# A change to a kernel

A Trainium2 kernel in raw Bass. Each change is traced through the code before it is run; then its result is given, and at the end why.

## The inputs

From the reference program:

~~~python
D_MODEL = 1024
BATCH = 1
SEQ = 256
DEPTH = 2
N_MIXERS = 2
EPS = 1e-6
ML_H = 4
ML_DV = 2 * D_MODEL // ML_H
ML_DQK = ML_DV // 2
ML_QK = ML_H * ML_DQK
ML_V = ML_H * ML_DV
ML_PROJ = 2 * ML_QK + 2 * ML_V + 2 * ML_H
ML_CHUNK = 64
CONV_K = 4
DA_DH = 64
DA_DV = 2 * DA_DH
DA_H = D_MODEL // DA_DV
DA_QK = DA_H * 2 * DA_DH
DA_PROJ = 2 * DA_QK + DA_H * DA_DV
DA_EPS = 1e-5
Q_BLOCK = 128
N_GROUPS = 4
EXPERTS_PER_GROUP = 8
N_EXPERTS = N_GROUPS * EXPERTS_PER_GROUP
TOP_K_IN_GROUP = 2
D_EXPERT = D_MODEL // 4
TOK_BLOCK = 128
kernel_name = 'hybrid_mlstm_diffattn_hmoe'
_drawn_inputs = setup_inputs
def setup_inputs(seed: int = 0) -> dict:
    key = jax.random.key(seed)
    ks = jax.random.split(key, 32)
    n_a = (DEPTH + 1) // 2
    n_b = DEPTH // 2
    D = D_MODEL
    def nrm(k, shape, scale):
        return jax.random.normal(k, shape, jnp.float32) * scale
    return {
        'x': nrm(ks[0], (BATCH, SEQ, D), 1.0),
        'norm_mix': 1.0 + nrm(ks[1], (DEPTH, D), 0.01),
        'norm_ffn': 1.0 + nrm(ks[2], (DEPTH, D), 0.01),
        'ml_w_in': nrm(ks[3], (n_a, D, ML_PROJ), D ** -0.5),
        'ml_conv': nrm(ks[4], (n_a, CONV_K, 2 * ML_QK), 0.5),
        'ml_b_i': nrm(ks[5], (n_a, ML_H), 0.1),
        'ml_b_f': jnp.linspace(3.0, 6.0, ML_H)[None, :] + nrm(ks[6], (n_a, ML_H), 0.01),
        'ml_norm': 1.0 + nrm(ks[7], (n_a, ML_V), 0.01),
        'ml_w_out': nrm(ks[8], (n_a, ML_V, D), ML_V ** -0.5),
        'da_w_in': nrm(ks[9], (n_b, D, DA_PROJ), D ** -0.5),
        'da_lq1': nrm(ks[10], (n_b, DA_DH), 0.1),
        'da_lk1': nrm(ks[11], (n_b, DA_DH), 0.1),
        'da_lq2': nrm(ks[12], (n_b, DA_DH), 0.1),
        'da_lk2': nrm(ks[13], (n_b, DA_DH), 0.1),
        'da_norm': 1.0 + nrm(ks[14], (n_b, DA_DV), 0.01),
        'da_w_out': nrm(ks[15], (n_b, DA_H * DA_DV, D), (DA_H * DA_DV) ** -0.5),
        'moe_w_group': nrm(ks[16], (DEPTH, D, N_GROUPS), D ** -0.5),
        'moe_b_group': nrm(ks[17], (DEPTH, N_GROUPS), 0.01),
        'moe_w_expert': nrm(ks[18], (DEPTH, D, N_EXPERTS), D ** -0.5),
        'moe_b_expert': nrm(ks[19], (DEPTH, N_EXPERTS), 0.01),
        'moe_w_gu': nrm(ks[20], (DEPTH, N_EXPERTS, D, 2 * D_EXPERT), D ** -0.5),
        'moe_w_down': nrm(ks[21], (DEPTH, N_EXPERTS, D_EXPERT, D), D_EXPERT ** -0.5),
        'final_norm': 1.0 + nrm(ks[22], (D,), 0.01),
    }
def setup_inputs(seed=0):
    import zlib
    import numpy as np
    out = dict(_drawn_inputs(seed))
    spreads = {}
    factors = {'ml_b_i': 64.0,
     'ml_norm': 12.755,
     'da_lq1': 6.59,
     'da_norm': 31.059,
     'moe_b_group': 26.403,
     'moe_b_expert': 10.792,
     'final_norm': 30.831,
     'norm_ffn': 6.371}
    for name, (base, spread) in spreads.items():
        noise = np.random.default_rng([zlib.crc32(name.encode()), seed]).standard_normal(out[name].shape)
        drawn = base * np.exp(spread * noise) if base else spread * noise
        out[name] = __import__('jax').numpy.asarray(drawn.astype(out[name].dtype))
    for name, factor in factors.items():
        out[name] = (out[name] * factor).astype(out[name].dtype)
    return out
~~~

## The kernel

This version passes the check below. Parts that the changes do not touch are left out, as marked.

~~~python
import math
from contextlib import ExitStack
import concourse.bass as bass
from concourse import mybir
F32 = mybir.dt.float32
F32R = mybir.dt.float32r
BF16 = mybir.dt.bfloat16
I32 = mybir.dt.int32
ALU = mybir.AluOpType
ACT = mybir.ActivationFunctionType
AX_X = mybir.AxisListType.X
P = 128
D = 1024
T = 256
NT = T // P
DC = D // P
EPS = 1e-6
HM = 4
DQK = 256
DV = 512
QC = 2 * HM * DQK // P
# ... lines 22 to 24 left out
HA = 8
DH = 64
DVA = 128
DA_EPS = 1e-5
# ... lines 29 to 31 left out
F = D // 4
LOGITS = G + E
BIG = 1e30
LAMBDA_INIT = 0.8 - 0.6 * math.exp(-0.3 * 1)
UNIT = 2048
RING = 12
CH = 512
# ... lines 39 to 44 stand in the diff
UE = 3
U_ML_IN = 24
U_ML_OUT = 8
U_MOE = UE * E
U_DA_IN = 12
U_DA_OUT = 4
U0_ML_OUT = U_ML_IN
U0_MOE0 = U0_ML_OUT + U_ML_OUT
U0_DA_IN = U0_MOE0 + U_MOE
U0_DA_OUT = U0_DA_IN + U_DA_IN
U0_MOE1 = U0_DA_OUT + U_DA_OUT
U_ALL = U0_MOE1 + U_MOE
SPLIT0 = {"ml_in": 0, "ml_out": U_ML_IN}
SPLIT0["da_in"] = U_ML_IN + U_ML_OUT
SPLIT0["da_out"] = SPLIT0["da_in"] + U_DA_IN
# ... lines 60 to 64 left out
N_COL = sum(hi - lo for _, _, lo, hi in COL_RUNS)
def column(wide, base, rank):
    at = 0
    for w, b, lo, hi in COL_RUNS:
        if (w, b) == (wide, base) and lo <= rank < hi:
            return at + rank - lo
        at += hi - lo
# ... lines 72 to 82 left out
PARTS = []
# ... lines 84 to 93 left out
C_MLN = TAPS * QC
C_DAN = C_MLN + VC
N_COLS = C_DAN + 1
def program(nc, x, norm_mix, norm_ffn, ml_w_in, ml_conv, ml_b_i, ml_b_f, ml_norm, ml_w_out,
# ... lines 98 to 100 left out
    with ExitStack() as ctx:
        def sb(name, shape, dt=F32):
            return ctx.enter_context(nc.sbuf_tensor(name, shape, dt))
        def sem(name):
            return ctx.enter_context(nc.semaphore(name))
        ring = sb("ring", [P, RING, UNIT])
        xres = sb("xres", [P, NT, D])
        xTh = sb("xTh", [P, DC, T], F32R)
        xTl = sb("xTl", [P, DC, T], F32R)
        wh = sb("wh", [P, BUFS, CH], F32R)
        wl = sb("wl", [P, BUFS, CH], F32R)
        big = sb("big", [P, 12 * 1024])
        qkT = big[:, 0:QC * T].rearrange("p (c t) -> p c t", c=QC)
        v_sb = big[:, 4096:8192].rearrange("p (i v) -> p i v", i=NT)
        og = big[:, 8192:12288].rearrange("p (i v) -> p i v", i=NT)
        vA = big[:, 4096:6144].rearrange("p (i v) -> p i v", i=NT)
        Xs = big[:, 0:DC * XS].rearrange("p (c s) -> p c s", c=DC)
        xn = big[:, 6144:8192].rearrange("p (i d) -> p i d", i=NT)
        w_row = big[:, 8192:8192 + XS].rearrange("p (o s) -> p o s", o=1)
        pos_row = big[:, 8960:8960 + 2 * T].rearrange("p (k t) -> p k t", k=2)
        hit_w = big[:, 9728:10752].rearrange("p (i s) -> p i s", i=NT)
        hit_t = big[:, 10752:11264]
        xw = big[:, 11264:12288].rearrange("p (b c s) -> p b c s", b=2, c=DC)
        wk = sb("wk", [P, 2304])
# ... lines 125 to 130 stand in the diff
        sg_sb = wk[:, 768:1024].rearrange("p (b f) -> p b f", b=2)
        lgT = wk[0:LOGITS, 1536:1536 + T]
        gr = wk[0:HM, 0:8 * T].rearrange("h (r t) -> h r t", t=T)
        hitT = sb("hitT", [P, 2, T], F32R)
        rel = sb("rel", [P, N_COL])
        rank_of = sb("rank_of", [E, N_COL])
        pick = sb("pick", [E, N_COL])
# ... lines 138 to 142 left out
        conv_u = sb("conv_u", [P, 2, T])
        iota = conv_u[:, :, :].rearrange("p b t -> p (b t)")
        lam_in = wk[:, 0:4 * DH].rearrange("p (n k) -> p n k", n=4)
        lam_x = wk[:, 4 * DH:6 * DH].rearrange("p (n k) -> p n k", n=2)
        ident = sb("ident", [P, P])
        neg_ts = sb("neg_ts", [P, P])
        ident_b = sb("ident_b", [P, P], BF16)
        neg_qk = sb("neg_qk", [P, P], BF16)
        att_r = sb("att_r", [P, HA, 4])
        ones = sb("ones", [P, P])
        earlier = sb("earlier", [P, P])
# ... lines 154 to 176 left out
        st = sb("st", [P, 64])
# ... lines 178 to 182 left out
        ps = ctx.enter_context(nc.psum_tensor("ps", [P, 8, 512], F32))
        unit_loaded = [sem(f"unit_loaded{i}") for i in range(RING)]
        h_made = sem("h_made")
        l_made = sem("l_made")
        chunk_used = sem("chunk_used")
# ... lines 188 to 256 left out
        qk_ready = sem("qk_ready")
        vo_read = sem("vo_read")
# ... lines 259 to 264 left out
        hms = sem("hms")
        hroot = sem("hroot")
# ... lines 267 to 277 left out
        lam_p = sem("lam_p")
        lam_e = sem("lam_e")
        asc_mm = sem("asc_mm")
        asc_max = sem("asc_max")
        aex = sem("aex")
        aw_ready = sem("aw_ready")
        aw_T = sem("aw_T")
# ... lines 285 to 290 stand in the diff
        wm_in = ml_w_in[0].rearrange("(p c) n -> p c n", c=DC)
        wd_in = da_w_in[0].rearrange("(p c) n -> p c n", c=DC)
        wm_out = ml_w_out[0].rearrange("(c p) n -> p c n", p=P)
        wd_out = da_w_out[0].rearrange("(c p) n -> p c n", p=P)
        def unit(u):
            return ring[:, u % RING, :]
        def unit_is_there(eng, u):
            eng.wait_ge(unit_loaded[u % RING], 16 * (u // RING + 1))
        block = ctx.enter_context(nc.Block())
        MIX = [("ml_in", 0, U_ML_IN), ("ml_out", U0_ML_OUT, U_ML_OUT), ("da_in", U0_DA_IN, U_DA_IN), ("da_out", U0_DA_OUT, U_DA_OUT)]
        def slot_free(sp, u):
# ... lines 302 to 304 left out
            for stage, u0, n in MIX:
                if u0 <= old < u0 + n:
                    sp.wait_ge(l_made, 4 * (SPLIT0[stage] + old - u0 + 1))
                    return
            layer = 0 if old < U0_DA_IN else 1
# ... lines 310 to 312 left out
        def _(sp):
            def load(u, src, shape):
                slot_free(sp, u)
                dst = unit(u).rearrange("p (c n) -> p c n", c=shape)
                sp.dma_start(dst, src).then_inc(unit_loaded[u % RING], 16)
            def load_in(u0, w, blocks):
                for nb in blocks:
                    for k in range(2):
                        load(u0 + 2 * nb + k, w[:, 4 * k:4 * k + 4, nb * CH:(nb + 1) * CH], 4)
# ... lines 322 to 324 left out
            def moe(layer):
# ... lines 326 to 329 left out
                for slot, rank in enumerate(slot_ranks()):
                    at = column(*((64, 0) if rank < 15 else (32, 0)), rank)
# ... lines 332 to 367 left out
        def _(pool):
# ... lines 369 to 373 left out
            def done(ins):
                steps[0] += 1
                ins.then_inc(pool_step, 1)
                pool.wait_ge(pool_step, steps[0])
# ... lines 378 to 400 left out
            at, made = 0, 1
# ... lines 402 to 420 left out
        def _(act):
            warmed = [0]
            def warm(func):
                if warmed[0]:
                    act.wait_ge(act_warm, warmed[0])
                nc.scalar.activation(warm_out[:], warm_in[:], func).then_inc(act_warm, 1)
                warmed[0] += 1
            def norm(n):
                if n:
                    warm(ACT.Sqrt)
                for i in range(NT):
# ... lines 432 to 435 left out
                    nc.scalar.activation(xn[:, i, :], xres[:, i, :], ACT.Square,
                                         accum_out=st[:, i:i + 1]).then_inc(squares, 1)
                    act.wait_ge(ms_ready, NT * n + i + 1)
                    nc.scalar.activation(st[:, 4 + i:5 + i], st[:, 2 + i:3 + i], ACT.Sqrt).then_inc(root_ready, 1)
            def evac_T(n, g_col):
                for c in range(DC):
                    act.wait_ge(xn_T, 4 * n + c // 2 + 1)
                    nc.scalar.mul(xTh[:, c, :], ps[:, 4 + c // 2, c % 2 * T:(c % 2 + 1) * T], g_col[:, c:c + 1]).then_inc(xh_ready, 1)
            def make_h(ch, c, src):
                if ch >= BUFS:
                    act.wait_ge(chunk_used, ch - (BUFS - 1))
                nc.scalar.copy(wh[:, c % BUFS, :], src).then_inc(h_made, 1)
            def first_h(u0, ch0, n=BUFS):
                unit_is_there(act, u0)
                for c in range(n):
                    make_h(ch0 + c, c, unit(u0)[:, c * CH:(c + 1) * CH])
            def output(u0, ch0, chunks, T0, n, g_cols):
                def pair(b):
                    act.wait_ge(y_T, T0 // 2 + b + 1)
                    for c in (2 * b, 2 * b + 1):
                        nc.scalar.mul(xTh[:, c % DC, :], ps[:, 4 + b % 4, c % 2 * T:(c % 2 + 1) * T], g_cols(c)).then_inc(yh_ready, 1)
# ... lines 457 to 464 left out
            def split_block(u0, ch0, nb, after, there=BUFS):
                for c in range(there if nb == 0 else 0, DC):
                    u = u0 + 2 * nb + c // 4
                    if c % 4 == 0:
                        unit_is_there(act, u)
                    make_h(ch0 + 8 * nb + c, c, unit(u)[:, c % 4 * CH:(c % 4 + 1) * CH])
                    if nb and c in AFTER:
                        after(nb - 1, AFTER.index(c))
# ... lines 473 to 478 left out
            def ml_after(nb, k):
                c = 4 * nb + k
                if nb < 4:
                    act.wait_ge(chunk_used, 8 * (nb + 1))
                    if c >= 2:
                        act.wait_ge(qk_ready, c - 1)
                    w = par[:, C_CONV + (TAPS - 1) * QC + c:C_CONV + (TAPS - 1) * QC + c + 1]
                    nc.scalar.mul(conv_u[:, c % 2, :], ps[:, c % 8, 0:T], w).then_inc(conv_tap, 1)
                if 0 < c <= QC:
                    act.wait_ge(conv_done, c)
                    nc.scalar.activation(qkT[:, c - 1, :], conv_u[:, (c - 1) % 2, :], ACT.Silu).then_inc(qk_ready, 1)
                if nb >= 4 and k % 2 == 0:
                    b, i = (nb - 4) % 4, k // 2
                    act.wait_ge(chunk_used, 8 * (nb + 1))
                    src = ps[:, (2 * b + i) % 8, :]
                    if nb < 8:
                        nc.scalar.copy(v_sb[:, i, b * DV:(b + 1) * DV], src).then_inc(vo_read, 1)
                    else:
                        nc.scalar.activation(og[:, i, b * DV:(b + 1) * DV], src, ACT.Sigmoid).then_inc(vo_read, 1)
            act.wait_ge(gates_mm, 1)
            for nb in range(12):
                split_block(0, 0, nb, ml_after, ML_FIRST)
                if nb == 4:
                    act.wait_ge(lam_p, 2)
                    nc.scalar.activation(lam_s[:, 2:4], lam_s[:, 0:2], ACT.Exp).then_inc(lam_e, 1)
                if nb == 6:
                    act.wait_ge(gate_pre, 1)
                    nc.scalar.activation(gr[:, 2, :], gr[:, 1, :], ACT.Exp, scale=-1.0).then_inc(act_step, 1)
                    act.wait_ge(act_step, 1)
                    nc.scalar.activation(gr[:, 3, :], gr[:, 2, :], ACT.Ln, bias=1.0).then_inc(gate_exp, 1)
                if nb == 8:
                    act.wait_ge(gate_rows, 1)
                    nc.scalar.activation(gr[:, 7, :], gr[:, 6, :], ACT.Exp, scale=-1.0).then_inc(gate_emt, 1)
            warm(ACT.Exp)
            act.wait_ge(gate_cols, 1)
            for h in range(HM):
                act.wait_ge(dm_ready, h + 1)
                nc.scalar.activation(wT[:, h, 0:256], wT[:, h, 0:256], ACT.Exp, bias=gc[:, 0, h:h + 1]).then_inc(wt_ready, 1)
                nc.scalar.activation(wT[:, h, 256:384], wT[:, h, 256:384], ACT.Exp, bias=gc[:, 1, h:h + 1]).then_inc(wt_ready, 1)
# ... lines 518 to 521 left out
            for h in range(HM):
                for i in range(NT):
# ... lines 524 to 527 left out
                    nc.scalar.activation(iota, ps[:, 4 + 2 * (h % 2) + i, :], ACT.Square, scale=st[:, 48 + k:49 + k],
                                         accum_out=st[:, 40 + k:41 + k]).then_inc(hsq, 1)
                if h == HM - 2:
                    act.wait_ge(hms, 1)
                    nc.scalar.activation(st[:, 16:22], st[:, 8:14], ACT.Sqrt).then_inc(hroot, 1)
            act.wait_ge(hms, 2)
            nc.scalar.activation(st[:, 22:24], st[:, 14:16], ACT.Sqrt).then_inc(hroot, 1)
            output(U0_ML_OUT, 4 * SPLIT0["ml_out"], VC, 0, 0, lambda c: par[:, C_MLN + c:C_MLN + c + 1])
            def experts(layer):
                n0 = layer * N_PART
                def window(n):
                    part = PARTS[n]
                    if n >= 2:
                        act.wait_ge(gu_mm, n0 + n - 1)
                    at = act.value_load(first_at[0:1, part.col:part.col + 1], min_val=0, max_val=XS - part.wide)
                    nc.scalar.copy(xw[:, n % 2, :, 0:part.wide], Xs[:, :, bass.ds(at, part.wide)]).then_inc(xw_ready, 1)
                def y_high(n):
                    part = PARTS[n]
                    act.wait_ge(y_mm, n0 + n + 1)
                    nc.scalar.copy(yh[:, 0:8 * part.wide], ps[:, 7, 0:8 * part.wide]).then_inc(yh_made, 1)
# ... lines 548 to 553 left out
                for n, part in enumerate(PARTS):
# ... lines 555 to 557 left out
                    nc.scalar.activation(sg_sb[:, n % 2, 0:2 * part.wide], ps[:, 4 + n % 2, 0:2 * part.wide], ACT.Silu).then_inc(sg_ready, 1)
# ... lines 559 to 563 left out
            def moe(layer):
# ... lines 565 to 567 left out
                warm(ACT.Exp)
                act.wait_ge(log_mm, layer + 1)
                nc.scalar.copy(lgT, ps[0:LOGITS, 0, 0:T]).then_inc(lgT_ready, 1)
                nc.scalar.copy(xnh, xn).then_inc(xnh_ready, 1)
                act.wait_ge(gneg, layer + 1)
                for i in range(NT):
                    nc.scalar.activation(rt[:, 0, i, 0:G], lg[:, i, 0:G], ACT.Exp, bias=st[:, 18 + i:19 + i],
                                         accum_out=st[:, 20 + i:21 + i]).then_inc(gsum, 1)
                act.wait_ge(ediff, layer + 1)
                nc.scalar.activation(st[:, 28:30], st[:, 26:28], ACT.Exp).then_inc(eexp, 1)
                warm(ACT.Silu)
                for c in range(0, DC, 2):
                    act.wait_ge(gath_mm, DC * layer + c + 1)
                    nc.scalar.mul(Xs[:, c, 0:NPOS], ps[:, c, :], g_ffn[:, layer, c:c + 1]).then_inc(xs_act, 1)
# ... lines 582 to 584 left out
            first_h(U0_DA_IN, 4 * SPLIT0["da_in"])
            evac_T(2, g_mix[:, 1, :])
            def da_after(nb, k):
                if nb < 4:
                    c = 4 * nb + k
                    act.wait_ge(chunk_used, 4 * SPLIT0["da_in"] + 8 * (nb + 1))
                    nc.scalar.copy(qkT[:, c, :], ps[:, c % 8, 0:T]).then_inc(qk_ready, 1)
                elif k % 2 == 0:
# ... lines 593 to 604 stand in the diff
                        k = 4 * b + 2 * i + c
# ... lines 606 to 636 stand in the diff
        @block.vector
        def _(dve):
            steps = [0]
            def done(ins):
                steps[0] += 1
                ins.then_inc(dve_step, 1)
                dve.wait_ge(dve_step, steps[0])
            def norm(n):
                for i in range(NT):
                    dve.wait_ge(squares, NT * n + i + 1)
                    nc.vector.tensor_scalar(st[:, 2 + i:3 + i], st[:, i:i + 1], 1.0 / D, EPS, ALU.mult, ALU.add).then_inc(ms_ready, 1)
                    dve.wait_ge(root_ready, NT * n + i + 1)
                    done(nc.vector.reciprocal(st[:, 6 + i:7 + i], st[:, 4 + i:5 + i]))
                    if n < 4:
                        nc.vector.tensor_scalar(xn[:, i, :], xres[:, i, :], st[:, 6 + i:7 + i], None, ALU.mult).then_inc(xn_ready, 1)
                    else:
                        dve.wait_ge(g_fin_loaded, 16)
                        nc.vector.scalar_tensor_tensor(out=xn[:, i, :], in0=xres[:, i, :], scalar=st[:, 6 + i:7 + i],
                                                       in1=ring[:, 0, 0:D], op0=ALU.mult, op1=ALU.mult).then_inc(out_ready, 1)
            def evac_T(n, g_col):
                for c in range(DC):
                    if c % 2 == 0:
                        dve.wait_ge(xh_ready, DC * n + c + 2)
                    nc.vector.scalar_tensor_tensor(out=xTl[:, c, :], in0=ps[:, 4 + c // 2, c % 2 * T:(c % 2 + 1) * T],
                                                   scalar=g_col[:, c:c + 1], in1=xTh[:, c, :].bitcast(F32),
                                                   op0=ALU.mult, op1=ALU.subtract).then_inc(xl_ready, 1)
            def make_l(ch, c, src):
                dve.wait_ge(h_made, ch + 1)
                b = c % BUFS
                nc.vector.tensor_tensor(wl[:, b, :], src, wh[:, b, :].bitcast(F32), ALU.subtract).then_inc(l_made, 1)
            def first_l(u0, ch0, n=BUFS):
                for c in range(n):
                    make_l(ch0 + c, c, unit(u0)[:, c * CH:(c + 1) * CH])
            def output(u0, ch0, chunks, T0, n, g_cols):
                def pair(b):
                    dve.wait_ge(yh_ready, T0 + 2 * b + 2)
                    for c in (2 * b, 2 * b + 1):
                        nc.vector.scalar_tensor_tensor(out=xTl[:, c % DC, :], in0=ps[:, 4 + b % 4, c % 2 * T:(c % 2 + 1) * T],
                                                       scalar=g_cols(c), in1=xTh[:, c % DC, :].bitcast(F32),
                                                       op0=ALU.mult, op1=ALU.subtract).then_inc(yl_ready, 1)
# ... lines 677 to 683 left out
            def split_block(u0, ch0, nb, after, there=BUFS):
                for c in range(there if nb == 0 else 0, DC):
                    make_l(ch0 + 8 * nb + c, c, unit(u0 + 2 * nb + c // 4)[:, c % 4 * CH:(c % 4 + 1) * CH])
                    if nb and c in AFTER:
                        after(nb - 1, AFTER.index(c))
# ... lines 689 to 691 left out
            def residual(n, signal, count):
                for i in range(NT):
                    for half in range(2):
                        dve.wait_ge(signal, count)
                        sl = xres[:, i, half * 512:(half + 1) * 512]
                        add = ps[:, 2 * i + half, :]
                        if signal is put_mm:
                            sl = sl.rearrange("p (q d) -> p q d", q=2)
                            add = ps[:, 2 * half:2 * half + 2, i * 256:(i + 1) * 256]
                        nc.vector.tensor_tensor(sl, sl, add, ALU.add).then_inc(res_done, 1)
# ... lines 702 to 711 left out
            nc.vector.tensor_copy(gT, ps[0:2 * HM, 7, 0:T]).then_inc(gates_copied, 1)
# ... lines 713 to 728 left out
            for nb in range(12):
                split_block(0, 0, nb, ml_after, ML_FIRST)
                if nb == 3:
                    dve.wait_ge(consts_loaded, CONSTS)
                    for n in range(2):
                        nc.vector.tensor_tensor_reduce(out=lam_x[:, n, :], in0=lam_in[:, 2 * n, :], in1=lam_in[:, 2 * n + 1, :],
                                                       scale=1.0, scalar=0.0, op0=ALU.mult, op1=ALU.add,
                                                       accum_out=lam_s[:, n:n + 1]).then_inc(lam_p, 1)
# ... lines 737 to 741 left out
                if nb == 6:
                    dve.wait_ge(gates_sel, 1)
                    nc.vector.tensor_scalar(gr[:, 0, :], ps[0:HM, 7, 0:T], b_i[:, 0:1], None, ALU.add).then_inc(gates_read, 1)
                    nc.vector.tensor_scalar(gr[:, 4, :], ps[0:HM, 7, T:2 * T], b_f[:, 0:1], None, ALU.add).then_inc(gates_read, 1)
# ... lines 746 to 748 left out
                if nb == 7:
# ... lines 750 to 757 left out
                    nc.vector.tensor_tensor(gr[:, 6, :], gr[:, 4, :], gr[:, 2, :], ALU.add).then_inc(gate_rows, 1)
# ... lines 759 to 762 left out
            for h in range(HM):
# ... lines 764 to 766 left out
                nc.vector.tensor_tensor(wT[:, h, T:T + P], R[:, P:T], neg_ts[:], ALU.add).then_inc(dm_ready, 1)
            def head_out(h):
                b = h % 2
                dve.wait_ge(pv_mm, h + 1)
                done(nc.vector.tensor_copy(st[:, 56:58], ps[:, b, 0:2]))
                done(nc.vector.scalar_tensor_tensor(out=st[:, 58:60], in0=st[:, 56:58], scalar=-1.0, in1=st[:, 56:58],
                                                    op0=ALU.mult, op1=ALU.max))
                done(nc.vector.tensor_tensor(st[:, 60:62], st[:, 58:60], gc[:, :, HM + h], ALU.max))
                done(nc.vector.reciprocal(st[:, 48 + 2 * h:50 + 2 * h], st[:, 60:62]))
                for i in range(NT):
                    sl = og[:, i, h * DV:(h + 1) * DV]
                    dve.wait_ge(vo_read, 8 + 2 * h + i + 1)
                    nc.vector.scalar_tensor_tensor(out=sl, in0=ps[:, 4 + 2 * b + i, :], scalar=st[:, 48 + 2 * h + i:49 + 2 * h + i], in1=sl,
                                                   op0=ALU.mult, op1=ALU.mult).then_inc(y_ready, 1)
            def head_rms(heads, k):
                lo, hi = 2 * heads[0], 2 * heads[-1] + 2
                dve.wait_ge(hsq, hi)
                nc.vector.tensor_scalar(st[:, 8 + lo:8 + hi], st[:, 40 + lo:40 + hi], 1.0 / DV, EPS, ALU.mult, ALU.add).then_inc(hms, 1)
                dve.wait_ge(hroot, k + 1)
# ... lines 786 to 790 left out
            for h in range(HM):
# ... lines 792 to 795 left out
                nc.vector.scalar_tensor_tensor(out=sT[:, h % 2, :], in0=ps[:, 2 + h % 2, 0:384], scalar=DQK ** -0.5,
                                               in1=wT[:, h, :], op0=ALU.mult, op1=ALU.mult).then_inc(s_ready, 1)
# ... lines 798 to 806 left out
            def experts(layer):
                n0 = layer * N_PART
                def a_turned(n):
                    part = PARTS[n]
                    at = dve.value_load(first_at[0:1, part.col:part.col + 1], min_val=0, max_val=XS - part.wide)
                    dve.wait_ge(a_T, n0 + n + 1)
                    nc.vector.tensor_tensor(aT[:, :, 0:part.wide], ps[:, 6, 0:2 * part.wide].rearrange("p (k s) -> p k s", k=2),
                                            w_row[:, :, bass.ds(at, part.wide)].to_broadcast([P, 2, part.wide]), ALU.mult).then_inc(aT_ready, 1)
                def put_rows(n):
                    part = PARTS[n]
# ... lines 817 to 820 left out
                    nc.vector.scalar_tensor_tensor(out=hitT[:, n % 2, :], in0=pos_row[:, 1, :], scalar=mine, in1=hitT[:, n % 2, :].bitcast(F32),
                                                   op0=ALU.is_equal, op1=ALU.add).then_inc(hitT_made, 1)
                def y_low(n):
                    part = PARTS[n]
# ... lines 825 to 827 left out
                for n, part in enumerate(PARTS):
# ... lines 829 to 834 left out
                    nc.vector.tensor_tensor(a_sb[:, n % 2, 0:2 * part.wide], sg_sb[:, n % 2, 0:2 * part.wide],
                                            ps[:, 4 + n % 2, 2 * part.wide:4 * part.wide], ALU.mult).then_inc(a_ready, 1)
# ... lines 837 to 841 left out
            def moe(layer):
# ... lines 843 to 851 left out
                nc.vector.tensor_scalar(st[:, 18:20], st[:, 16:18], -1.0, None, ALU.mult).then_inc(gneg, 1)
# ... lines 853 to 871 left out
                nc.vector.tensor_tensor(rt[:, 5, :, :], rt[:, 3, :, :], rt[:, 4, :, :], ALU.add).then_inc(asg_ready, 1)
# ... lines 873 to 898 left out
                nc.vector.tensor_reduce(cols[:, 3:4], prod, AX_X, ALU.add).then_inc(pick_ready, 1)
# ... lines 900 to 913 left out
                for i in range(NT):
                    done(nc.vector.tensor_scalar(hit[:, i, :], iota, st[:, 56 + i:57 + i], None, ALU.is_equal))
                    nc.vector.scalar_tensor_tensor(out=hit[:, i, :], in0=iota, scalar=st[:, 58 + i:59 + i], in1=hit[:, i, :].bitcast(F32),
                                                   op0=ALU.is_equal, op1=ALU.add).then_inc(hit_ready, 1)
                dve.wait_ge(cols_mm, 2 * layer + 2)
                nc.vector.tensor_copy(col_cnt[:], ps[:, 1, 0:N_COL])
                done(nc.vector.tensor_tensor(col_pos[:], ps[:, 1, N_COL:2 * N_COL], rel[:], ALU.add))
                nc.vector.tensor_scalar(first_at[:], col_pos[0:1, :], -1.0, None, ALU.add).then_inc(firsts_known, 1)
                done(nc.vector.tensor_tensor(col_cnt[:], col_cnt[:], rel[:], ALU.is_ge))
                dve.wait_ge(firsts_known, layer + 1)
                done(nc.vector.tensor_tensor(col_pos[:], col_pos[:], col_cnt[:], ALU.mult))
                dve.wait_ge(pos_mm, layer + 1)
                nc.vector.tensor_copy(pos_row, ps[:, 2, :].rearrange("p (k t) -> p k t", k=2)).then_inc(pos_copied, 1)
                for i in range(NT):
                    done(nc.vector.tensor_scalar(hit_w[:, i, :], iota, st[:, 56 + i:57 + i], st[:, 16 + i:17 + i],
                                                 ALU.is_equal, ALU.mult))
                    done(nc.vector.tensor_scalar(hit_t, iota, st[:, 58 + i:59 + i], st[:, 30 + i:31 + i],
                                                 ALU.is_equal, ALU.mult))
                    nc.vector.tensor_tensor(hit_w[:, i, :], hit_w[:, i, :], hit_t, ALU.add).then_inc(hitw_ready, 1)
                for c in range(1, DC, 2):
                    dve.wait_ge(gath_mm, DC * layer + c + 1)
                    nc.vector.tensor_scalar(Xs[:, c, 0:NPOS], ps[:, c, :], g_ffn[:, layer, c:c + 1], None,
                                            ALU.mult).then_inc(xs_dve, 1)
                dve.wait_ge(wrow_mm, layer + 1)
                nc.vector.tensor_copy(w_row[:, 0, 0:NPOS], ps[:, 1, :]).then_inc(wrow_copied, 1)
                dve.wait_ge(wrow_copied, layer + 1)
                dve.wait_ge(pads_zero, 3 * (layer + 1))
                experts(layer)
                residual(n, put_mm, N_PART * (layer + 1))
            moe(0)
# ... lines 944 to 951 stand in the diff
                for i in range(NT):
# ... lines 953 to 960 stand in the diff
                done(nc.vector.scalar_tensor_tensor(out=st[:, 56:58], in0=st[:, 24 + 4 * b:28 + 4 * b:2], scalar=lam_s[:, 5:6],
                                                    in1=att_r[:, h, 1:4:2], op0=ALU.mult, op1=ALU.mult))
                for i in range(NT):
                    seg = slice(i * P, (2 * i + 1) * P)
# ... lines 965 to 982 stand in the diff
        @block.tensor
        def _(pe):
            def split_mm(dst, lhs, rhs, start, stop):
                pe.matmul(dst, lhs[0], rhs[0], start=start, stop=False)
                pe.matmul(dst, lhs[1], rhs[0], start=False, stop=False)
                return pe.matmul(dst, lhs[0], rhs[1], start=False, stop=stop)
            def input_T(n):
                if n:
                    pe.wait_ge(res_done, 4 * n)
                for i in range(NT):
                    pe.wait_ge(xn_ready, NT * n + i + 1)
                    for c in range(DC):
                        col = (c % 2) * T + i * P
                        mm = pe.transpose(ps[:, 4 + c // 2, col:col + P], xn[:, i, c:D:DC], ident[:])
                        if i == NT - 1 and c % 2:
                            mm.then_inc(xn_T, 1)
                if n == 0:
                    pe.wait_ge(tables_made, 1)
                    pe.wait_ge(par_loaded, 48)
                    pe.transpose(ps[:, 0, 0:N_COLS], par_rows[:], ident[0:N_COLS, 0:N_COLS]).then_inc(par_T, 1)
# ... lines 1003 to 1005 left out
            def x_tile(c, i):
                return xTh[:, c, i * P:(i + 1) * P], xTl[:, c, i * P:(i + 1) * P]
            def w_chunk(ch, cols=slice(0, CH)):
                return wh[:, ch % BUFS, cols], wl[:, ch % BUFS, cols]
            def project_T(ch0, nb, n):
                for c in range(DC):
                    if nb == 0:
                        pe.wait_ge(xl_ready, DC * n + c + 1)
                    ch = ch0 + 8 * nb + c
                    pe.wait_ge(l_made, ch + 1)
                    for cc in range(4):
                        mm = split_mm(ps[:, (nb % 2) * 4 + cc, 0:T], w_chunk(ch, slice(cc * P, (cc + 1) * P)),
                                      (xTh[:, c, :], xTl[:, c, :]), c == 0, c == DC - 1)
                    mm.then_inc(chunk_used, 1)
            def project(ch0, nb, bank):
                for c in range(DC):
                    ch = ch0 + 8 * nb + c
                    pe.wait_ge(l_made, ch + 1)
                    for i in range(NT):
                        mm = split_mm(ps[:, bank + i, :], x_tile(c, i), w_chunk(ch), c == 0, c == DC - 1)
                    mm.then_inc(chunk_used, 1)
            def output(ch0, chunks, T0, to_T, before):
# ... lines 1028 to 1037 left out
                for c in range(chunks):
                    pe.wait_ge(yl_ready, T0 + c + 1)
                    for half in range(2):
                        ch = ch0 + 2 * c + half
                        pe.wait_ge(l_made, ch + 1)
                        for i in range(NT):
                            mm = split_mm(ps[:, 2 * i + half, :], x_tile(c % DC, i), w_chunk(ch), c == 0, c == chunks - 1)
                        mm.then_inc(chunk_used, 1)
# ... lines 1046 to 1053 left out
            def gate_parts():
                pe.wait_ge(vo_read, 12)
# ... lines 1056 to 1064 left out
                pe.wait_ge(qk_ready, QC)
# ... lines 1066 to 1073 left out
            for nb in range(12):
# ... lines 1075 to 1086 left out
                else:
                    pe.wait_ge(vo_read, 2 * (nb - 7))
# ... lines 1089 to 1098 left out
            for h in range(HM):
                if h + 1 < HM:
                    scores(h + 1)
                if h < 2:
                    pe.wait_ge(vo_read, 14 + 2 * h)
# ... lines 1104 to 1123 left out
            def experts(layer):
                n0, u0 = layer * N_PART, (U0_MOE0, U0_MOE1)[layer]
                opened = set()
                def gate_up(n):
                    part = PARTS[n]
# ... lines 1129 to 1146 left out
                def turn_a(n):
                    part = PARTS[n]
# ... lines 1149 to 1156 left out
                def put(n):
                    part = PARTS[n]
# ... lines 1159 to 1171 left out
                def down(n):
                    part = PARTS[n]
# ... lines 1174 to 1195 left out
            def moe(layer):
# ... lines 1197 to 1221 left out
                for k in range(2):
                    for i in range(NT):
                        mm = pe.matmul(ps[:, 2, k * T + i * P:k * T + (i + 1) * P], st[:, 56 + 2 * k + i:57 + 2 * k + i].to_broadcast([P, P]), ident[:],
# ... lines 1225 to 1240 left out
                for i in range(NT):
                    mm = pe.matmul(ps[:, 1, :], ones[:], hit_w[:, i, :], start=(i == 0), stop=(i == NT - 1))
                mm.then_inc(wrow_mm, 1)
                pe.wait_ge(xs_act, 4 * layer + 4)
                pe.wait_ge(xs_dve, 4 * layer + 4)
                pe.wait_ge(wrow_copied, layer + 1)
                experts(layer)
# ... lines 1248 to 1253 stand in the diff
                    for c in range(2):
# ... lines 1255 to 1297 stand in the diff
            output(4 * SPLIT0["da_out"], HA, VC, lambda dst, c, i: pe.transpose(dst, og[:, i, c * P:(c + 1) * P], ident[:]), da_before)
            moe(1)
CONSTS = 16 * (3 + 2 * 6 + 4)
_INS = ['x', 'norm_mix', 'norm_ffn', 'ml_w_in', 'ml_conv', 'ml_b_i', 'ml_b_f', 'ml_norm', 'ml_w_out',
        'da_w_in', 'da_lq1', 'da_lk1', 'da_lq2', 'da_lk2', 'da_norm', 'da_w_out',
        'moe_w_group', 'moe_b_group', 'moe_w_expert', 'moe_b_expert', 'moe_w_gu', 'moe_w_down', 'final_norm']
def kernel(**inputs):
# ... lines 1305 to 1313 left out
    args.append(nc.dram_tensor("out_0_dram", (1, T, D), F32, kind="ExternalOutput").ap())
# ... lines 1315 to 1317 left out
~~~

## The check

Each version is built for the chip and then run in the instruction-level simulator with its race detector on. The run must end, and the outputs must be finite and agree with the reference within bounds. A version can fail by a data race, a semaphore race, a deadlock, NaN or inf, wrong values, a read of memory that it has not written, or a refusal by the build. The simulator fills memory that was never written with NaN and refuses most reads of bytes that still belong to an earlier tile. The race detector takes semaphore waits and drains, with what follows from them, as order. Queue order serves between TensorE's matmuls and transposes, except in the row-tile case below; on another engine it does not order a compute instruction's write after an earlier compute instruction's read, whatever the distance. It also counts as data races, when nothing orders them, two engines on one PSUM bank and 32-partition quadrant, reads included; two matmuls from different row tiles of one tiling mode into one bank and quadrant; and two Pool instructions in which different Q7 cores both read or both write the same 16 partitions, the cores being counted from each operand's start partition. A wait on an engine's compute instruction covers its earlier compute instructions. Most reads of SBUF or PSUM bytes last written under another tensor's name are refused, padding included.

## Change 1, to the kernel above

~~~diff
--- before.py
+++ after.py
@@ -39,6 +39,11 @@
 BUFS = 4
 ML_FIRST = 2
 AFTER = (2, 4, 6, 7)
+SCORES_AT = (3, 6, 8, 11, 13, 16, 18, 20)
+TURN_AT = (9, 10, 11, 13, 16, 18, 20, 23)
+VALUES_AT = (17, 19, 21, 22)
+VALUE_BANK = (7, 7, 7, 7, 7, 0, 1, 2)
+AHEAD = 3
 NPOS = 2 * T
 W_TOP = 256
 XS = NPOS + W_TOP
@@ -125,6 +130,7 @@
         wT = wk[:, 0:4 * 384].rearrange("p (h n) -> p h n", h=HM)
         ew = wk[:, 0:4 * 384].rearrange("p (b c n) -> p b c n", b=2, c=2)
         sT = wk[:, 1536:2304].rearrange("p (b n) -> p b n", b=2)
+        awT = [big[:, 6144 + 384 * h:6528 + 384 * h] for h in range(5)] + [big[:, 9216:9600], big[:, 9600:9984], big[:, 11264:11648]]
         diag = wk[:, 0:2 * HM * P].rearrange("p (h i t) -> p h i t", h=HM, i=NT)
         aT = wk[:, 0:128].rearrange("p (k s) -> p k s", k=2)
         a_sb = wk[:, 512:768].rearrange("p (b f) -> p b f", b=2)
@@ -285,6 +291,7 @@
         awT_ready = sem("awT_ready")
         apv = sem("apv")
         apv_read = sem("apv_read")
+        att_sq = sem("att_sq")
         g_fin_loaded = sem("g_fin_loaded")
         out_ready = sem("out_ready")
         out_stored = sem("out_stored")
@@ -593,12 +600,11 @@
                     b, i = nb - 4, k // 2
                     act.wait_ge(chunk_used, 4 * SPLIT0["da_in"] + 8 * (nb + 1))
                     nc.scalar.copy(vA[:, i, b * 512:(b + 1) * 512], ps[:, 4 * b + i, :]).then_inc(vo_read, 1)
-            for nb in range(6):
-                split_block(U0_DA_IN, 4 * SPLIT0["da_in"], nb, da_after)
-            warm(ACT.Exp)
             def exps(h):
                 b = h % 2
                 act.wait_ge(asc_max, h + 1)
+                if h >= 2:
+                    act.wait_ge(aw_T, h - 1)
                 for i in range(NT):
                     seg = slice(i * P, (2 * i + 1) * P)
                     for c in range(2):
@@ -606,31 +612,63 @@
                         nc.scalar.activation(ew[:, b, c, seg], ps[:, 2 * (1 - b) + c, seg], ACT.Exp,
                                              bias=st[:, 16 + k:17 + k], scale=DH ** -0.5,
                                              accum_out=st[:, 24 + k:25 + k]).then_inc(aex, 1)
-            def head_out(h):
+            def keep_turned(h):
+                act.wait_ge(aw_T, h + 1)
+                nc.scalar.copy(awT[h], ps[:, 6, 0:384]).then_inc(awT_ready, 1)
+            def head_squares(h):
                 act.wait_ge(apv, h + 1)
                 if h:
-                    act.wait_ge(apv_read, h)
-                for i in range(NT):
-                    nc.scalar.activation(conv_u[:, i, 0:DVA], ps[:, 6 + h % 2, i * P:(i + 1) * P], ACT.Square,
-                                         scale=att_r[:, h, 2 * i:2 * i + 1], accum_out=st[:, 40 + HA * i + h:41 + HA * i + h])
-                for i in range(NT):
-                    mul = nc.scalar.mul(og[:, i, h * DVA:(h + 1) * DVA], ps[:, 6 + h % 2, i * P:(i + 1) * P], att_r[:, h, 2 * i:2 * i + 1])
-                mul.then_inc(apv_read, 1)
-            exps(0)
-            for k in range(4):
-                da_after(5, k)
-            for h in range(HA):
-                act.wait_ge(aw_T, h + 1)
-                nc.scalar.copy(sT[:, h % 2, :], ps[:, 4 + h % 2, 0:384]).then_inc(awT_ready, 1)
-                if h + 1 < HA:
-                    exps(h + 1)
-                if h:
-                    head_out(h - 1)
-            first_h(U0_DA_OUT, 4 * SPLIT0["da_out"])
-            head_out(HA - 1)
+                    act.wait_ge(att_sq, h)
+                for i in range(NT):
+                    sq = nc.scalar.activation(conv_u[:, i, 0:DVA], ps[:, VALUE_BANK[h], i * P:(i + 1) * P], ACT.Square,
+                                              scale=att_r[:, h, 2 * i:2 * i + 1], accum_out=st[:, 40 + HA * i + h:41 + HA * i + h])
+                sq.then_inc(att_sq, 1)
+            def values_kept(b, i):
+                act.wait_ge(chunk_used, 4 * SPLIT0["da_in"] + 8 * (b + 5))
+                nc.scalar.copy(vA[:, i, b * 512:(b + 1) * 512], ps[:, 4 + i, :]).then_inc(vo_read, 1)
+            def half_root(half):
+                act.wait_ge(hms, 3 + half)
+                own = st[:, 40:56].rearrange("p (i h) -> p i h", i=NT)[:, :, half * HA // 2:(half + 1) * HA // 2]
+                nc.scalar.activation(own, own, ACT.Sqrt).then_inc(hroot, 1)
+            for nb in range(3):
+                split_block(U0_DA_IN, 4 * SPLIT0["da_in"], nb, da_after)
+            warm(ACT.Exp)
+            for g in range(24):
+                nb, c = 3 + g // 8, g % 8
+                u = U0_DA_IN + 2 * nb + c // 4
+                if c % 4 == 0:
+                    unit_is_there(act, u)
+                make_h(4 * SPLIT0["da_in"] + 8 * nb + c, c, unit(u)[:, c % 4 * CH:(c % 4 + 1) * CH])
+                if g == 3:
+                    for k in range(4):
+                        da_after(2, k)
+                at = g - AHEAD
+                if at == 8:
+                    for k in range(4):
+                        da_after(3, k)
+                if at == 16:
+                    for i in range(NT):
+                        values_kept(0, i)
+                if at in TURN_AT and TURN_AT.index(at) < HA - 2:
+                    keep_turned(TURN_AT.index(at))
+                if at == 9:
+                    exps(2)
+                elif at in SCORES_AT and at != 8:
+                    exps(SCORES_AT.index(at))
+                if at in VALUES_AT[:2]:
+                    head_squares(VALUES_AT.index(at))
+            keep_turned(6)
+            head_squares(2)
+            head_squares(3)
+            keep_turned(7)
             warm(ACT.Sqrt)
-            act.wait_ge(hms, 3)
-            nc.scalar.activation(st[:, 40:56], st[:, 40:56], ACT.Sqrt).then_inc(hroot, 1)
+            half_root(0)
+            first_h(U0_DA_OUT, 4 * SPLIT0["da_out"], 3)
+            values_kept(1, 0)
+            make_h(4 * SPLIT0["da_out"] + 3, 3, unit(U0_DA_OUT)[:, 3 * CH:4 * CH])
+            for h in range(4, HA):
+                head_squares(h)
+            half_root(1)
             output(U0_DA_OUT, 4 * SPLIT0["da_out"], HA, VC, 2, lambda c: lam_s[:, 6:7])
             moe(1)
             norm(4)
@@ -944,8 +982,6 @@
             norm(2)
             first_l(U0_DA_IN, 4 * SPLIT0["da_in"])
             evac_T(2, g_mix[:, 1, :])
-            for nb in range(6):
-                split_block(U0_DA_IN, 4 * SPLIT0["da_in"], nb, lambda nb, k: None)
             def maxima(h):
                 k = 4 * (h % 2)
                 dve.wait_ge(asc_mm, h + 1)
@@ -953,8 +989,7 @@
                     red = nc.vector.tensor_reduce(st[:, 8 + k + 2 * i:10 + k + 2 * i], ps[:, 2 - k // 2:4 - k // 2, i * P:(2 * i + 1) * P], AX_X, ALU.max)
                 done(red)
                 nc.vector.tensor_scalar(st[:, 16 + k:20 + k], st[:, 8 + k:12 + k], -DH ** -0.5, None, ALU.mult).then_inc(asc_max, 1)
-            maxima(0)
-            for h in range(HA):
+            def combine(h):
                 b = h % 2
                 dve.wait_ge(aex, 4 * (h + 1))
                 done(nc.vector.reciprocal(att_r[:, h, :], st[:, 24 + 4 * b:28 + 4 * b]))
@@ -965,18 +1000,51 @@
                     nc.vector.scalar_tensor_tensor(out=ew[:, b, 0, seg], in0=ew[:, b, 1, seg], scalar=st[:, 56 + i:57 + i], in1=ew[:, b, 0, seg],
                                                    op0=ALU.mult, op1=ALU.add).then_inc(aw_ready, 1)
                 dve.wait_ge(aw_ready, 2 * h + 2)
-                if h + 1 < HA:
-                    maxima(h + 1)
-            first_l(U0_DA_OUT, 4 * SPLIT0["da_out"])
-            dve.wait_ge(apv_read, HA)
-            nc.vector.tensor_scalar(st[:, 40:56], st[:, 40:56], 1.0 / DVA, DA_EPS, ALU.mult, ALU.add).then_inc(hms, 1)
-            dve.wait_ge(hroot, 3)
-            done(nc.vector.reciprocal(st[:, 40:56], st[:, 40:56]))
-            for half in range(2):
+            def head_out_att(h):
+                dve.wait_ge(apv, h + 1)
+                for i in range(NT):
+                    mul = nc.vector.tensor_scalar(og[:, i, h * DVA:(h + 1) * DVA], ps[:, VALUE_BANK[h], i * P:(i + 1) * P],
+                                                  att_r[:, h, 2 * i:2 * i + 1], None, ALU.mult)
+                mul.then_inc(apv_read, 1)
+            def half_squares(half):
+                own = st[:, 40:56].rearrange("p (i h) -> p i h", i=NT)[:, :, half * HA // 2:(half + 1) * HA // 2]
+                dve.wait_ge(att_sq, HA // 2 * (half + 1))
+                nc.vector.tensor_scalar(own, own, 1.0 / DVA, DA_EPS, ALU.mult, ALU.add).then_inc(hms, 1)
+            def half_out(half):
+                own = st[:, 40:56].rearrange("p (i h) -> p i h", i=NT)[:, :, half * HA // 2:(half + 1) * HA // 2]
+                dve.wait_ge(hroot, 3 + half)
+                done(nc.vector.reciprocal(own, own))
+                dve.wait_ge(apv_read, HA // 2 * (half + 1))
                 for i in range(NT):
                     o = og[:, i, half * HA // 2 * DVA:(half + 1) * HA // 2 * DVA].rearrange("p (h v) -> p h v", h=HA // 2)
                     r = st[:, 40 + HA * i + half * HA // 2:40 + HA * i + (half + 1) * HA // 2].rearrange("p (h o) -> p h o", o=1)
                     nc.vector.tensor_tensor(o, o, r.to_broadcast([P, HA // 2, DVA]), ALU.mult).then_inc(y_ready, 1)
+            for nb in range(3):
+                split_block(U0_DA_IN, 4 * SPLIT0["da_in"], nb, lambda nb, k: None)
+            for g in range(24):
+                nb, c = 3 + g // 8, g % 8
+                make_l(4 * SPLIT0["da_in"] + 8 * nb + c, c, unit(U0_DA_IN + 2 * nb + c // 4)[:, c % 4 * CH:(c % 4 + 1) * CH])
+                at = g - AHEAD
+                if at in SCORES_AT:
+                    maxima(SCORES_AT.index(at))
+                    if at != 8:
+                        combine(SCORES_AT.index(at))
+                if at == 9:
+                    combine(2)
+                if at in VALUES_AT[:2]:
+                    head_out_att(VALUES_AT.index(at))
+            head_out_att(2)
+            head_out_att(3)
+            half_squares(0)
+            first_l(U0_DA_OUT, 4 * SPLIT0["da_out"], 3)
+            dve.wait_ge(chunk_used, 4 * SPLIT0["da_in"] + 8 * 6)
+            nc.vector.tensor_copy(vA[:, 1, 512:1024], ps[:, 5, :]).then_inc(vo_read, 1)
+            half_out(0)
+            make_l(4 * SPLIT0["da_out"] + 3, 3, unit(U0_DA_OUT)[:, 3 * CH:4 * CH])
+            for h in range(4, HA):
+                head_out_att(h)
+            half_squares(1)
+            half_out(1)
             output(U0_DA_OUT, 4 * SPLIT0["da_out"], HA, VC, 2, lambda c: lam_s[:, 6:7])
             moe(1)
             norm(4)
@@ -1248,6 +1316,7 @@
             moe(0)
             input_T(2)
             def a_scores(h):
+                pe.wait_ge(qk_ready, QC + max(12, HA + h + 1))
                 if h >= 2:
                     pe.wait_ge(aex, 4 * (h - 1))
                 for i in range(NT):
@@ -1255,43 +1324,60 @@
                         bank = ps[:, 2 - 2 * (h % 2) + c, :]
                         lo, hi = i * P, (2 * i + 1) * P
                         part = slice(c * DH, (c + 1) * DH)
-                        if i:
-                            pe.matmul(bank[:, lo:lo + P], qkT[part, h, P:T], qkT[part, HA + h, 0:P], start=True, stop=True)
-                        pe.matmul(bank[:, hi - P:hi], qkT[part, h, i * P:(i + 1) * P], qkT[part, HA + h, i * P:(i + 1) * P], start=True, stop=False)
-                        mm = pe.matmul(bank[:, hi - P:hi], ident_b[:], neg_qk[:], start=False, stop=True)
+                        pe.matmul(bank[:, lo:hi], qkT[part, h, i * P:(i + 1) * P], qkT[part, HA + h, 0:(i + 1) * P],
+                                  start=True, stop=False, skip_group_check=True)
+                        mm = pe.matmul(bank[:, hi - P:hi], ident_b[:], neg_qk[:], start=False, stop=True, skip_group_check=True)
                 mm.then_inc(asc_mm, 1)
-            for nb in range(6):
-                if nb in (2, 3):
-                    pe.wait_ge(qk_ready, QC + 4 * (nb - 1))
-                if nb < 4:
-                    project_T(4 * SPLIT0["da_in"], nb, 2)
-                    continue
-                if nb == 4:
-                    pe.wait_ge(qk_ready, QC + 12)
+            def turn_probs(h):
+                pe.wait_ge(aw_ready, 2 * h + 2)
+                if h:
+                    pe.wait_ge(awT_ready, h)
                 else:
-                    pe.wait_ge(qk_ready, 2 * QC)
-                    a_scores(0)
-                project(4 * SPLIT0["da_in"], nb, 4 * (nb - 4))
-            pe.wait_ge(vo_read, 18)
-            a_scores(1)
-            pe.wait_ge(vo_read, 20)
-            for h in range(HA):
-                pe.wait_ge(aw_ready, 2 * h + 2)
-                if h >= 2:
-                    pe.wait_ge(awT_ready, h - 1)
+                    pe.wait_ge(qk_ready, QC + 15)
                 for n in range(3):
-                    mm = pe.transpose(ps[:, 4 + h % 2, n * P:(n + 1) * P], ew[:, h % 2, 0, n * P:(n + 1) * P], ident[:])
+                    mm = pe.transpose(ps[:, 6, n * P:(n + 1) * P], ew[:, h % 2, 0, n * P:(n + 1) * P], ident[:])
                 mm.then_inc(aw_T, 1)
-                if h + 2 < HA:
-                    a_scores(h + 2)
+            def values(h):
                 pe.wait_ge(awT_ready, h + 1)
-                if h >= 2:
-                    pe.wait_ge(apv_read, h - 1)
+                if 0 < h and VALUE_BANK[h] == VALUE_BANK[h - 1]:
+                    pe.wait_ge(apv_read, h)
+                    pe.wait_ge(att_sq, h)
                 for i in range(NT):
                     for s in range(i + 1):
-                        mm = pe.matmul(ps[:, 6 + h % 2, i * P:(i + 1) * P], sT[:, h % 2, (i + s) * P:(i + s + 1) * P],
+                        mm = pe.matmul(ps[:, VALUE_BANK[h], i * P:(i + 1) * P], awT[h][:, (i + s) * P:(i + s + 1) * P],
                                        vA[:, s, h * DVA:(h + 1) * DVA], start=(s == 0), stop=(s == i))
                 mm.then_inc(apv, 1)
+            for nb in range(3):
+                if nb == 2:
+                    pe.wait_ge(qk_ready, QC + 4)
+                project_T(4 * SPLIT0["da_in"], nb, 2)
+            for g in range(24):
+                nb, c = 3 + g // 8, g % 8
+                ch = 4 * SPLIT0["da_in"] + 8 * nb + c
+                if g in SCORES_AT:
+                    a_scores(SCORES_AT.index(g))
+                if g in TURN_AT:
+                    turn_probs(TURN_AT.index(g))
+                if g in VALUES_AT:
+                    values(VALUES_AT.index(g))
+                if g == 0:
+                    pe.wait_ge(qk_ready, QC + 8)
+                if g == 8:
+                    pe.wait_ge(qk_ready, QC + 14)
+                if g == 16:
+                    pe.wait_ge(vo_read, 18)
+                pe.wait_ge(l_made, ch + 1)
+                if g < 8:
+                    for cc in range(4):
+                        mm = split_mm(ps[:, 4 + cc, 0:T], w_chunk(ch, slice(cc * P, (cc + 1) * P)),
+                                      (xTh[:, c, :], xTl[:, c, :]), c == 0, c == DC - 1)
+                else:
+                    for i in range(NT):
+                        mm = split_mm(ps[:, 4 + i, :], x_tile(c, i), w_chunk(ch), c == 0, c == DC - 1)
+                mm.then_inc(chunk_used, 1)
+            pe.wait_ge(vo_read, 20)
+            for h in range(4, HA):
+                values(h)
             def da_before(c):
                 if c % (HA // 2) == 0:
                     pe.wait_ge(y_ready, 2 * HM + (2 if c == 0 else 4))
~~~

### Trace

1. Hunks in order.
 - Constants: `SCORES_AT`, `TURN_AT`, `VALUES_AT`, `VALUE_BANK`, `AHEAD`.
 - `awT`: eight 384-column views of `big`: 6144 to 8064 for h 0..4, then 9216, 9600, 11264.
 - Semaphore `att_sq`.
 - ScalarE: `exps` gains a wait on `aw_T`; `keep_turned`, `head_squares`, `values_kept`, `half_root` replace `head_out`; a 24-step loop interleaves them.
 - VectorE: `combine`, `head_out_att`, `half_squares`, `half_out`, the same 24 steps.
 - TensorE: `a_scores` uses one wide matmul plus mask; turns go to bank 6; values go to `VALUE_BANK`; 24 steps.

2. `big` layout. `qkT` takes 0:4096, `vA` 4096:6144, `og` 8192:12288 as two rows of 2048: i=0 at 8192:10240, i=1 at 10240:12288. Attention writes `og[:, i, 0:1024]`: 8192:9216 and 10240:11264. awT[5], awT[6] lie at 9216:9984 and awT[7] at 11264:11648, outside both. awT[0..4] lie over `xn` (6144:8192), whose readers are the input transposes; `xT` was evacuated before chunk_used rises, so that closes. Every awT read follows its copy under the same tensor `big`.

3. ScalarE counting for qk. Before: da_after(nb,k) for nb 0..3 gives 16 increments. `split_block` for nb 0..2 calls after(0), after(1): QC+8. Then g==3 gives da_after(2): QC+12; at==8 (g=11) gives da_after(3): QC+16. PE at g=0 waits QC+8: bank 4..7 from nb=1 read. PE nb=2 writes banks 0..3 after QC+4. Good.

4. a_scores(0) at g=3 waits QC+max(12,9)=QC+12. ScalarE g=3: make_h for chunk g=3, then da_after(2), waiting chunk_used through block 2. PE has done block 2 before g=0. Good. Scores 0 use banks 2,3. Keys: HA+h with h=0 is qkT chunk 8, produced in nb=2 (8..11). Scores h=3 need chunk 11: QC+12. h=4 needs chunk 12: QC+13, and max(12,13) matches.

5. PE at g=8 waits QC+14, then writes banks 4 and 5. nb=3 outputs are in banks 4..7; chunks 12, 13 are in banks 4, 5. Bank 6 (chunk 14) is overwritten by turn_probs(0), which waits QC+15; bank 7 (chunk 15) by values(0) at g=17. Does anything order that read first? a_scores(7) at g=20 waits QC+16. At g=17 values(0) needs `awT_ready` ≥ 1; keep_turned(0) on ScalarE follows da_after(3) in queue, each with qk_ready increments. A wait on an engine's compute instruction covers its earlier compute instructions. Order closes.

6. Deadlock check around g=8..11. PE at g=8: a_scores(2) with wait aex ≥ 4 (exps(0)). SCORES_AT index 2 is 8. PE waits QC+14, which ScalarE produces at its g=11. ScalarE at g=11 first does make_h for g 8..11. make_h of flat ch waits chunk_used ≥ ch-3. For g=11 that means 8 chunks of this phase used (g 0..7): available before PE's g=8. Good. da_after(3) waits block 3 used, 8 chunks. Good. So AHEAD=3 is exactly in reach.
 General rule: ScalarE at at=g-3, having made chunk g, requires PE to have finished chunk g-4=at-1, then handles items PE issues before chunk at. PE items at `at` precede its chunk `at`; PE's waits there must be met by ScalarE work at smaller positions.

7. Run PE item waits.
 - g=3: a_scores(0), QC+12 from ScalarE g=3 before at≥1. Fine; make_h at g=3 needs chunk_used of chunk -1. Fine.
 - ScalarE at=3 (g=6): exps(0) waits asc_max 1; VectorE at=3: maxima(0), combine(0). combine waits aex 4. Fine.
 - g=6: a_scores(1), QC+12. ScalarE g=9: exps(1).
 - g=8: a_scores(2) waits aex≥4. Fine. Banks 2,3: also read by maxima(0), exps(0); aex follows asc_max.
 - g=9: turn_probs(0): aw_ready 2 and QC+15 (ScalarE g=11). ScalarE g=11 needs chunk 7 used only. Fine.
 - ScalarE at=8 (g=11): da_after(3). at=9 (g=12): keep_turned(0), then exps(2). VectorE at=8: maxima(2), at=9: combine(2). exps(2) waits asc_max 3 and aw_T ≥1. Fine. ScalarE g=12 make_h needs chunk 8 used; PE chunk 8 is issued before g=9. Fine.
 - g=10: turn_probs(1): aw_ready 4, awT_ready 1. awT_ready 1 comes at ScalarE g=12, requiring make_h(12), chunk 8 used, and aw_T 1. PE has chunk 9 used before. aw_ready 4 at VectorE at=6 (g=9). Fine.
 - g=11: a_scores(3) waits aex≥8: done. turn_probs(2): aw_ready 6 (VectorE combine(2) at g=12, which needs aex 12 from exps(2) at ScalarE g=12), awT_ready 2: keep_turned(1) at ScalarE at=10, g=13. make_h(13) needs chunk_used for chunk 9; done. VectorE g=13 not blocked. Fine. VectorE g=12 make_l needs h_made. Fine.

8. Later.
 - ScalarE at=11 (g=14): keep_turned(2), exps(3): aw_T≥2, asc_max 4 by VectorE at=11. make_h(14) needs chunk 10 used, issued before g=11. Fine.
 - g=13: a_scores(4): aex≥12; turn(3): aw_ready 8 (VectorE g=14), awT_ready 3 (g=14). Fine.
 - g=16: a_scores(5): aex≥16 (exps(3)), turn(4): aw_ready 10 (exps(4) at ScalarE g=16, make_h(16) needs chunk 12 used), awT_ready 4. Fine.
 - PE g=16 wait vo_read 18: values_kept(0,·) at at=16, ScalarE g=19: make_h(19) needs chunk 15 used; fine. vo_read base is 16; +2 = 18. ScalarE g=17,18 have at=14,15: nothing. Fine.
 - g=17: values(0): awT_ready 1. vA halves: vA columns 0:512 from b=0, heads 0..3. Covered by vo_read 18 at g=16. Values 4..7 need 20.
 - g=18: a_scores(6): aex≥20 (exps(4)). turn(5): aw_ready 12: exps(5) at at=16, g=19; keep_turned(4) too. Fine.
 - g=19: values(1) bank 7: apv_read 1, att_sq 1, produced at at=17, g=20: make_h(20) needs chunk 16 used; ScalarE at g=20 waits apv 1. Fine.
 - g=20: a_scores(7): aex≥24; turn(6): aw_ready 14: exps(6) at at=18, g=21; chunk 17 used. awT_ready 6: keep_turned(5) at at=18. Fine.
 - g=21: values(2): att_sq 2 at at=19, g=22, chunk 18 used. Fine. g=22: values(3): att_sq 3: head_squares(2), after ScalarE's loop. ScalarE g=23: make_h(23) needs chunk 19 used; at=20: exps(7) needs aw_T≥6: fine. `keep_turned(6)` has h-index 6 excluded in loop, done after. PE aw_T 7 at g=20. Then head_squares(2), (3), keep_turned(7). apv 4 at PE g=22; apv_read 3 by VectorE head_out_att(2). PE g=23: turn(7): aw_ready 16, awT_ready 7 from keep_turned(6). Fine.

9. Banks: values(4) bank 7 waits apv_read 4, att_sq 4. values(5) bank 0, values(6) bank 1, values(7) bank 2: no apv wait. Bank 0,1 were last scores for h=7 (odd: 2-2=0): banks 0,1; readers exps(7) and maxima(7). PE must be after these: turn_probs(7) waited aw_ready 16, after combine(7), after aex 32. Bank 2 from h=6 also earlier. Closed.
 The simultaneous bank use: bank 7 head_squares on ScalarE and head_out_att on VectorE both wait only apv≥h+1. Are the two readers ordered? Previously ScalarE alone read it. Now ScalarE `head_squares(h)` reads `ps[:, VALUE_BANK[h], ...]` and VectorE `head_out_att(h)` reads the same bank, all partitions, with only `dve.wait_ge(apv, h + 1)`. ScalarE waits apv and att_sq h; neither waits on the other. The Trainium skill's page "PSUM — Partial Sum Buffer" states that reads against reads of two engines on one bank and quadrant collide.

10. Is some indirect order present for h=0? VectorE at g=20 performs make_l(20), at=17: head_out_att(0). make_l waits h_made of chunk 20. ScalarE issues make_h(20), then head_squares(0). Nothing in head_squares waits for VectorE, and head_out_att(0) waits nothing from att_sq. So the reads are unordered; both begin when apv reaches 1. The same holds at every h.

11. Compare similar pairs elsewhere: evac_T VectorE waits `xh_ready` at even c for c+2, so it reads a bank only after both ScalarE reads; `output` waits `yh_ready`. Those pairs are ordered; this one is not. Also values_kept(1,0) reads bank 4 while VectorE reads bank 5: separate.

12. Remaining: half_squares waits att_sq 4 before rewriting st columns; half_root waits hms 3. hms before was 2, so 3 then 4; hroot base 2, so 3 and 4. The wide score matmul clears the bank's bits, then the mask matmul adds on the diagonal columns; for i=1, start clears bits for i=0, already finished. h=0 i=1 writes 128:384, fine.
 The `combine` st[:,56:58] write after earlier reads by the previous combine is covered by `dve.wait_ge(aw_ready, 2 * h + 2)`.
 exps(2) writes ew buffer 0 after aw_T 1: closed.

13. Ranking: no deadlock or count mismatch appears, and qk, awT and value addresses hold. The decisive item is `head_squares` on ScalarE against `head_out_att` on VectorE in bank 7, then 0, 1, 2, unordered on all quadrants, first at h=0. Forecast: the race detector reports a PSUM bank conflict.

Verdict before the run: it fails with a data race (chance of passing: 6 in 100).

### Result

The version failed with a data race.

~~~text
PsumBankConflict: PSUM bank conflict (core 0): DVE READ(ps) and the earlier Activation READ(ps) both use PSUM bank 7, partitions 0-31, and nothing orders them: the earlier instruction is Activation instruction #493 and engine DVE is only synchronized with Activation instructions through #491.
Prior Instruction I-3755 : ACT Activation out=[dt.float32@conv_u_set+256:[[512, 128], [1, 128]], dt.float32@st_set+48:[[64, 128], [1, 1]]] in=[dt.float32@ps_set+3712:[[4096, 128], [1, 128]], 0, dt.float32@att_r_set+2:[[32, 128], [1, 1]], 0] func=ActivationFunctionType.Square  update:S[att_sq]++1
Current Instruction I-6859 : DVE TensorScalarPtr wait:S[apv]>=1 out=[dt.float32@big_set+8192:[[12288, 128], [1, 128]]] in=[dt.float32@ps_set+3584:[[4096, 128], [1, 128]], dt.float32@att_r_set:[[32, 128], [1, 1]]] op0=AluOpType.mult reverse0=False op1=AluOpType.bypass reverse1=False apply_transpose=False is_tensor_scalar_addr=False is_scalar_tensor_tensor=False is_tensor_tensor_scan=False negate_second_output=False 
~~~

## Trying a fix

Steps 9 and 10 found it: Activation #493, the second square of `head_squares(0)`, and `head_out_att(0)`'s DVE read meet in bank 7 with only `apv` before each. The repair tried here orders DVE behind `att_sq` for the same head, in all eight calls.

~~~diff
--- before.py
+++ after.py
@@ -1003,4 +1003,5 @@
             def head_out_att(h):
                 dve.wait_ge(apv, h + 1)
+                dve.wait_ge(att_sq, h + 1)
                 for i in range(NT):
                     mul = nc.vector.tensor_scalar(og[:, i, h * DVA:(h + 1) * DVA], ps[:, VALUE_BANK[h], i * P:(i + 1) * P],
~~~

`att_sq` reaches h + 1 only after both squares of head h, so the two readers no longer overlap in banks 7, 0, 1 or 2. `head_squares(h)` never waits for `head_out_att(h)`, and next-head increments follow the counted ones. The risk is a cycle: `half_root(0)` needs `hms` 3, but heads 0 to 3 are squared earlier on ScalarE, so none closes. A hidden second fault is the larger doubt. Chance of passing: 86 in 100.

The patched version passed the check.

The pass confirms that the conflict between the two readers is gone and that the added wait closes no cycle; the patched version was not run on a chip. The patch cures the fault and gives up the overlap of the two reads, which was the fault. Put in place of the added wait, a wait for `apv_read` at h + 1 in `head_squares` would by the code also order them; with both waits, each reader would wait for the other. With the patch, the `att_sq` wait in `values` follows from the one on `apv_read`; it was not removed.

## Why change 1 failed

The rule stands in the message and on the Trainium skill's page on PSUM: ScalarE and VectorE may not be in one bank and quadrant at once, reads and other columns included. In the kernel before the change, ScalarE alone read the head output, for both squares and scaling in `head_out`.

The result on a chip would be harmed whenever the reads overlap: the page reports error 1004 and wrong data for this pair on trn2. This kernel was not run there.

The trace in hindsight. The forecast was right. Steps 9 and 10 decided it. One sentence is too strict: the general rule of step 6 asks for ScalarE work at smaller positions, but the wait for QC+14 before chunk 8 and the wait `vo_read >= 18` before chunk 16 are met by ScalarE work at the same position, which needs only the chunk before. Step 10's claim for later heads holds in the code, but the message shows only h = 0. The failing run settles neither the absence of deadlock (steps 6 to 8) nor the values. The patched version differs from the failing one by a single added wait and ran to the end with right values. It therefore supports the absence of deadlock in steps 6 to 8, since taking a wait away closes no cycle, and also steps 2 to 5 and the score layout of step 12.

To carry over. When a change puts accesses to one PSUM bank and quadrant on two engines, reads included, look for a wait or a chain of waits that orders one access after the other. A shared wait on the producing matmul does not order two readers against each other.
